# A change to a kernel

A Trainium2 kernel in Tile for eight cores. Each change is traced through the code before it is run; then its result is given, and at the end why.

## The inputs

From the reference program:

~~~python
D_MODEL = 2048
BATCH = 1
SEQ = 256
DEPTH = 2
GRID_W = 64
CTX_LEN = 256
HEAD_DIM = 128
H_A = 4
WIN_H = 8
WIN_W = 16
H_B = 8
KV_B = 2
H_C = 4
DC = HEAD_DIM // 2
Q_BLOCK = 128
ROPE_THETA = 10000.0
EPS = 1e-6
A_W = H_A * HEAD_DIM
B_QW = H_B * HEAD_DIM
B_KW = KV_B * HEAD_DIM
C_W = H_C * HEAD_DIM
GATE_W = 3 * D_MODEL
SPLITS = (A_W, A_W, A_W, A_W, B_QW, B_KW, B_KW, B_QW, C_W, C_W, C_W, C_W, GATE_W)
N_IN = sum(SPLITS)
kernel_name = "hybrid_natten_gqa_diffattn_prefix_dit"
_drawn_inputs = setup_float32
def setup_float32(seed: int = 0) -> dict:
    key = jax.random.key(0)
    ks = jax.random.split(key, 24)
    f32 = jnp.float32
    sd = D_MODEL ** -0.5
    def nrm(k, shape, s):
        return jax.random.normal(k, shape, f32) * s
    return {
        "x": nrm(ks[0], (BATCH, SEQ, D_MODEL), 1.0),
        "c": nrm(ks[1], (BATCH, D_MODEL), 1.0),
        "ctx": nrm(ks[2], (BATCH, CTX_LEN, D_MODEL), 1.0),
        "c_ctx": nrm(ks[3], (D_MODEL,), 1.0),
        "norm_w": 1.0 + nrm(ks[4], (DEPTH, D_MODEL), 0.02),
        "w_ada": nrm(ks[5], (DEPTH, D_MODEL, 3 * D_MODEL), 0.5 * sd),
        "b_ada": nrm(ks[6], (DEPTH, 3 * D_MODEL), 0.01),
        "w_in": nrm(ks[7], (DEPTH, D_MODEL, N_IN), sd),
        "b_gate": nrm(ks[8], (DEPTH, GATE_W), 0.01),
        "rpb": nrm(ks[9], (DEPTH, H_A, 2 * WIN_H - 1, 2 * WIN_W - 1), 0.02),
        "q_norm_w": 1.0 + nrm(ks[10], (DEPTH, HEAD_DIM), 0.02),
        "k_norm_w": 1.0 + nrm(ks[11], (DEPTH, HEAD_DIM), 0.02),
        "lam_q1": nrm(ks[12], (DEPTH, DC), 0.1),
        "lam_k1": nrm(ks[13], (DEPTH, DC), 0.1),
        "lam_q2": nrm(ks[14], (DEPTH, DC), 0.1),
        "lam_k2": nrm(ks[15], (DEPTH, DC), 0.1),
        "subln_w": 1.0 + nrm(ks[16], (DEPTH, HEAD_DIM), 0.02),
        "w_bo_a": nrm(ks[17], (DEPTH, A_W, D_MODEL), A_W ** -0.5),
        "w_bo_b": nrm(ks[18], (DEPTH, B_QW, D_MODEL), B_QW ** -0.5),
        "w_bo_c": nrm(ks[19], (DEPTH, C_W, D_MODEL), C_W ** -0.5),
        "w_out": nrm(ks[20], (DEPTH, D_MODEL, D_MODEL), sd),
        "final_norm_w": 1.0 + nrm(ks[21], (D_MODEL,), 0.02),
    }
def setup_float32(seed=0):
    import zlib
    import numpy as np
    out = dict(_drawn_inputs(seed))
    spreads = {}
    factors = {'norm_w': 8.0,
     'b_ada': 8.0,
     'b_gate': 8.0,
     'rpb': 8.0,
     'q_norm_w': 8.0,
     'k_norm_w': 8.0,
     'lam_q1': 7.184,
     'lam_k1': 5.605,
     'lam_q2': 6.353,
     'lam_k2': 8.0,
     'subln_w': 8.0,
     'final_norm_w': 2.763}
    for name, (base, spread) in spreads.items():
        noise = np.random.default_rng([zlib.crc32(name.encode()), seed]).standard_normal(out[name].shape)
        drawn = base * np.exp(spread * noise) if base else spread * noise
        out[name] = __import__('jax').numpy.asarray(drawn.astype(out[name].dtype))
    for name, factor in factors.items():
        out[name] = (out[name] * factor).astype(out[name].dtype)
    return out
def setup_inputs():
    return {k: jnp.asarray(v).astype(jnp.bfloat16) for k, v in setup_float32(0).items()}
~~~

## The kernel

This version passes the check below.

~~~python
import math
import numpy as np
import concourse.bass as bass
import concourse.tile as tile
from concourse import mybir
BF = mybir.dt.bfloat16
F16 = mybir.dt.float16
F32 = mybir.dt.float32
I32 = mybir.dt.int32
AF = mybir.ActivationFunctionType
OP = mybir.AluOpType
AX = mybir.AxisListType
GROUP = [list(range(8))]
EPS = 1e-6
ENGINES = [mybir.EngineType.PE, mybir.EngineType.SP, mybir.EngineType.Activation, mybir.EngineType.DVE, mybir.EngineType.Pool]
def input_shard_spec():
    return {}
def _tables():
    pos = np.arange(256)
    row, col = (pos // 64).astype(np.float32), (pos % 64).astype(np.float32)
    def angles(rot):
        n = rot // 4
        inv = (10000.0 ** (-np.arange(n, dtype=np.float32) / n)).astype(np.float32)
        return np.concatenate([row[:, None] * inv, col[:, None] * inv], -1)
    ab, ac = angles(128), angles(64)
    cos_b = np.concatenate([np.cos(ab)] * 2, -1)
    sin_b = np.concatenate([-np.sin(ab), np.sin(ab)], -1)
    cos_c = np.concatenate([np.cos(ac)] * 4, -1)
    sin_c = np.concatenate([-np.sin(ac), np.sin(ac)] * 2, -1)
    t = np.zeros((8, 128, 4, 2, 128), np.float32)
    s = np.zeros((8, 128, 8), np.float32)
    m = np.zeros((8, 128, 256), np.float32)
    c = np.arange(64)
    st = np.clip(c - 8, 0, 48)
    inwin = (c[None] >= st[:, None]) & (c[None] < st[:, None] + 16)
    wmask = np.where(inwin, 0.0, -1e30).astype(np.float32)
    wmask = np.tile(wmask, (2, 4))
    for p in range(8):
        is_c = p >= 4
        tabs = [cos_c if is_c else np.ones_like(cos_c), sin_c if is_c else np.zeros_like(sin_c), cos_b, sin_b]
        for i, a in enumerate(tabs):
            t[p, :, i] = a.reshape(2, 128, 128).transpose(1, 0, 2)
        lo = np.arange(128) < 64
        if is_c:
            s[p, :, 0] = np.where(lo, 64 ** -0.5, 0)
            s[p, :, 1] = np.where(lo, 0, 64 ** -0.5)
        else:
            s[p, :, 0] = 128 ** -0.5
            s[p, :, 1] = 128 ** -0.5
            m[p] = wmask
        s[p, :, 2] = 1.0 if is_c else 0.0
        s[p, :, 3] = 0.0 if is_c else 1.0
    return t.reshape(8, 128, 1024), s, m
def kernel(tc, ins, outs):
    from contextlib import ExitStack
    with ExitStack() as es:
        es.enter_context(tc.manual_schedule(engines=set(ENGINES)))
        _body(tc, ins, outs, es)
def _body(tc, ins, outs, es):
    import ml_dtypes
    nc = tc.nc
    out = outs[0]
    V, S, G, T, SP = nc.vector, nc.scalar, nc.gpsimd, nc.tensor, nc.sync
    pid = SP.partition_id()
    grp = SP.snap(pid // 4)
    hd = SP.snap(pid % 4)
    tabs_np, sc_np, mask_np = _tables()
    d_tab = nc.inline_tensor(tabs_np, name="c_tab")
    d_sc = nc.inline_tensor(sc_np, name="c_sc")
    d_mask = nc.inline_tensor(mask_np.astype(ml_dtypes.bfloat16), name="c_mask")
    cp = es.enter_context(tc.sbuf_pool(name="cp", bufs=1))
    wp = es.enter_context(tc.sbuf_pool(name="wp", bufs=1))
    ap_ = es.enter_context(tc.sbuf_pool(name="act", bufs=1))
    tp = es.enter_context(tc.sbuf_pool(name="tmp", bufs=2))
    pacc = es.enter_context(tc.psum_pool(name="pacc", bufs=4))
    ptr = es.enter_context(tc.psum_pool(name="ptr", bufs=2))
    psc = es.enter_context(tc.psum_pool(name="psc", bufs=2))
    def acc(n=512):
        return pacc.tile([128, n], F32, tag="acc", name="acc")
    def ptile(dt=F32, n=512):
        return ptr.tile([128, n], dt, tag="tr", name="tr")
    def after(inst, dep, why):
        tc.add_manual_dep(inst.ins, dep.ins.name, mybir.DependencyInfo(
            mybir.DependencyClass.Sync, mybir.DependencyReason.DATA), reason=why)
    chain = []
    IN_FLIGHT = 3.4
    def wdma(dst, src, paced=True, dep=None):
        n = 1
        for d in src.shape:
            n *= d
        cost = max(0.36, n * 2 / 333e3 * (2 if src.shape[-1] < 256 else 1))
        i = SP.dma_start(out=dst, in_=src)
        if dep is not None:
            after(i, dep, "order")
        if paced:
            tot = 0.0
            for prev, c in reversed(chain):
                if tot >= IN_FLIGHT:
                    after(i, prev, "pace")
                    break
                tot += c
        chain.append((i, cost))
        return i
    w_in, w_ada = ins["w_in"], ins["w_ada"]
    ident_t = cp.tile([128, 128], F32, name="ident")
    ident = ident_t[:]
    V.memset(ident, 1.0)
    ones_f = cp.tile([128, 128], F32, name="ones_f")
    V.memset(ones_f[:], 1.0)
    G.affine_select(out=ident, in_=ident, pattern=[[1, 128]], compare_op=OP.is_equal, fill=0.0, base=0, channel_multiplier=-1)
    warm = cp.tile([128, 1], F32, name="warm")
    rows0 = cp.tile([32, 128], BF, name="rows0")
    SP.dma_start(out=rows0[0:16, :], in_=ins["c"].rearrange("o (k p) -> (o k) p", p=128))
    SP.dma_start(out=rows0[16:32, :], in_=ins["c_ctx"].rearrange("(k p) -> k p", p=128))
    S.activation(warm[:], ones_f[:, 0:1], AF.Tanh)
    ada_w = {}
    def load_ada(l, parts, paced, first=False):
        src = w_ada[l].rearrange("(k p) n -> p k n", p=128)
        for j in parts:
            for h in range(2):
                t = (wp.tile([128, 8, 256], BF, name="ada", tag="wg%d_%d" % (j, h)) if first
                     else ap_.tile([128, 8, 256], BF, name="ada", tag="adas%d" % h))
                wdma(t[:], src[:, 8 * h:8 * h + 8, bass.ds(pid * 256 + 2048 * j, 256)], paced)
                ada_w[l, j, h] = t
    xT = ap_.tile([128, 2, 512], F32, name="xT")
    xown = ap_.tile([128, 4, 256], BF, name="xown", tag="qT0_1")
    for t in range(4):
        srcd = (ins["ctx"] if t < 2 else ins["x"])[0, (t % 2) * 128:(t % 2) * 128 + 128, bass.ds(pid * 256, 256)]
        wdma(xown[:, t, :], srcd, False)
    load_ada(0, (1,), False, first=True)
    rows1 = cp.tile([14, 256], BF, name="rows1")
    own_s = bass.ds(pid * 256, 256)
    SP.dma_start(out=rows1[0:6, :], in_=ins["b_ada"].rearrange("l (j n) -> (l j) n", j=3)[:, own_s])
    SP.dma_start(out=rows1[6:12, :], in_=ins["b_gate"].rearrange("l (j n) -> (l j) n", j=3)[:, own_s])
    SP.dma_start(out=rows1[12:14, :], in_=ins["norm_w"][:, own_s])
    rows2 = cp.tile([2, 128], BF, name="rows2")
    SP.dma_start(out=rows2[:], in_=ins["subln_w"][:, :])
    load_ada(0, (0,), True, first=True)
    identb = cp.tile([128, 128], BF, name="identb")
    identh = cp.tile([128, 128], F16, name="identh")
    V.tensor_copy(identb[:], ident)
    V.tensor_copy(identh[:], ident)
    ones_b = cp.tile([128, 1], BF, name="ones_b")
    V.memset(ones_b[:], 1.0)
    def rsqrt(dst, v, n, between=None):
        yi = tp.tile([128, n], I32, tag="rsq_i%d" % n, name="yi")
        y = tp.tile([128, n], F32, tag="rsq_y%d" % n, name="y")
        t = tp.tile([128, n], F32, tag="rsq_t%d" % n, name="t")
        V.tensor_scalar(yi[:], v.bitcast(I32), 1, None, op0=OP.logical_shift_right)
        V.tensor_scalar(y[:].bitcast(I32), yi[:], -1.0, float(0x5F1FFFF9), op0=OP.mult, op1=OP.add)
        c0 = 0.703952253
        for it, (a, b) in enumerate(((-c0, c0 * 2.38924456), (-0.5, 1.5))):
            V.tensor_tensor(t[:], y[:], y[:], op=OP.mult)
            if between:
                between()
            V.scalar_tensor_tensor(t[:], t[:], a, v, op0=OP.mult, op1=OP.mult)
            if between:
                between()
            V.scalar_tensor_tensor(dst if it else y[:], t[:], b, y[:], op0=OP.add, op1=OP.mult)
    def allgather(dst, src, *, pattern="R p f -> S p R f"):
        with tc.collective(replica_groups=GROUP, shared_outs=[dst], sems=1) as cc:
            (recv,) = cc.sems
            inc = cc.remote_dma_broadcast_einops(dst, src, remote_sem=recv, repeat=pattern)
            cc.wait_inc(recv, inc, acquire=[dst])
    def interleave(filler, steps, ratio=1):
        for _ in steps:
            for _ in range(ratio):
                next(filler, None)
    def drain_gen(g):
        for _ in g:
            pass
    p0 = ptile(BF, 64)
    T.transpose(p0[:, 0:32], rows0[:], identb[0:32, 0:32])
    vec0 = cp.tile([128, 32], F32, name="vec0")
    V.tensor_copy(vec0[:], p0[:, 0:32])
    csilu = cp.tile([128, 32], F32, name="csilu")
    cth = cp.tile([128, 32], F32, name="cth")
    S.activation(cth[:], vec0[:], AF.Tanh, scale=0.5)
    V.scalar_tensor_tensor(csilu[:], cth[:], 1.0, vec0[:], op0=OP.add, op1=OP.mult)
    cvec = cp.tile([128, 16, 4], F16, name="cvec")
    for i in range(2):
        cs = csilu[:, 16 * i:16 * i + 16]
        V.tensor_scalar(cvec[:, :, 2 * i], cs, 0.5, None, op0=OP.mult)
        V.scalar_tensor_tensor(cvec[:, :, 2 * i + 1], cs, 0.5, cvec[:, :, 2 * i], op0=OP.mult, op1=OP.subtract)
    ada_out = {}
    def ada_cols(l, js):
        for j in js:
            pt = ptile(F32, 16)
            for b in range(2):
                for k in range(16):
                    T.matmul(pt[:, 4 * b:4 * b + 4], ada_w[l, j, k // 8][:, k % 8, b * 128:(b + 1) * 128], cvec[:, k, :],
                             start=k == 0, stop=k == 15)
            o = cp.tile([128, 2, 2], F32, name="ada_%d_%d" % (l, j))
            V.tensor_reduce(o[:], pt[:, 0:8].rearrange("p (b i h) -> p b i h", b=2, i=2), axis=AX.X, op=OP.add)
            bia = vec1[:, 0:28].rearrange("p (b n) -> p b n", b=2)[:, :, 3 * l + j:3 * l + j + 1].to_broadcast([128, 2, 2])
            V.tensor_tensor(o[:], o[:], bia, op=OP.add)
            ada_out[l, j] = o
            yield
    def amul(dst, l):
        nw = vec1[:, 0:28].rearrange("p (b n) -> p b n", b=2)[:, :, 12 + l:13 + l].to_broadcast([128, 2, 2])
        return V.scalar_tensor_tensor(dst.rearrange("p (b i) -> p b i", b=2), ada_out[l, 1][:], 1.0, nw,
                                      op0=OP.add, op1=OP.mult)
    ss0 = cp.tile([128, 4], F32, name="ss0")
    sall0 = cp.tile([128, 8, 4], F32, name="sall_0")
    rstd0 = cp.tile([128, 4], F32, name="rstd0")
    rb0 = [ap_.tile([128, 256], F32, name="rb0_%d" % i, tag="sz%d" % i) for i in range(2)]
    def bcast_cols(cols):
        n = cols.shape[1]
        ps = ptile(F32, 256)
        for i in range(n):
            dgt = tp.tile([128, 128], F32, tag="dgt", name="dgt", bufs=4)
            V.tensor_scalar(dgt[:], ident, cols[:, i:i + 1], None, op0=OP.mult)
            T.matmul(ps[:, i * 128:(i + 1) * 128], ones_f[:], dgt[:], start=True, stop=True)
        return ps
    def own_T():
        for b in range(2):
            pt = ptile(BF, 512)
            for t in range(4):
                T.transpose(pt[:, t * 128:(t + 1) * 128], xown[:, t, b * 128:(b + 1) * 128], identb[:])
            V.tensor_copy(xT[:, b, :], pt[:])
    own_T()
    for t in range(4):
        jk = tp.tile([128, 256], BF, tag="w1k", name="jk", bufs=4)
        S.activation(jk[:], xown[:, t, :], AF.Square, accum_out=ss0[:, t:t + 1])
    allgather(sall0[:], ss0[:])
    tot0 = tp.tile([128, 4], F32, tag="tot", name="tot0")
    V.tensor_reduce(tot0[:], sall0[:].rearrange("p r f -> p f r"), axis=AX.X, op=OP.add)
    V.tensor_scalar(tot0[:], tot0[:], 1.0 / 2048, EPS, op0=OP.mult, op1=OP.add)
    rsqrt(rstd0[:], tot0[:], 4)
    def row0(s):
        V.tensor_copy(rb0[s][:], bcast_cols(rstd0[:, 2 * s:2 * s + 2])[:, 0:256])
    row0(0)
    p1 = ptile(BF, 32)
    for b in range(2):
        T.transpose(p1[:, 14 * b:14 * b + 14], rows1[:, 128 * b:128 * b + 128], identb[0:14, 0:14])
    T.transpose(p1[:, 28:30], rows2[:], identb[0:2, 0:2])
    vec1 = cp.tile([128, 30], F32, name="vec1")
    V.tensor_copy(vec1[:], p1[:, 0:30])
    bgh = cp.tile([128, 2, 6], F32, name="bgh")
    V.tensor_scalar(bgh[:], vec1[:, 0:28].rearrange("p (b n) -> p b n", b=2)[:, :, 6:12], 0.5, None, op0=OP.mult)
    drain_gen(ada_cols(0, (1, 0)))
    a0 = cp.tile([128, 4], F32, name="a0")
    c_done = amul(a0[:], 0)
    w_qkv, w_z, w_g, w_bo, w_o = {}, {}, {}, {}, {}
    NCH = [(0, 2), (2, 4), (4, 8), (8, 12), (12, 16)]
    chunk_of = {k: i for i, (a, b) in enumerate(NCH) for k in range(a, b)}
    def wq(k, a, b):
        i = chunk_of[k]
        return w_qkv[i][:, k - NCH[i][0], a:b]
    def load_qkv(l, chunks, dep=None, parts=(0, 1, 2, 3, 4, 5)):
        src = w_in[l].rearrange("(k p) n -> p k n", p=128)
        base = pid * 128 + grp * 4096
        offs = [base, 2048 + pid * 128, base + 512, 3072 + grp * 128, base + 1024, 3328 + grp * 128]
        for i in chunks:
            a, b = NCH[i]
            if 0 in parts:
                w_qkv[i] = wp.tile([128, b - a, 768], BF, name="wqkv", tag="wqkv%d" % i)
            for g in parts:
                wdma(w_qkv[i][:, :, g * 128:(g + 1) * 128], src[:, a:b, bass.ds(offs[g], 128)], dep=dep)
    def load_z(l):
        src = w_in[l].rearrange("(k p) n -> p k n", p=128)
        for h in range(2):
            w_z[h] = wp.tile([128, 8, 256], BF, name="wz", tag="wz%d" % h)
            for i, o in enumerate([pid * 128 + grp * 4096 + 1536, 3584 + pid * 128]):
                wdma(w_z[h][:, :, i * 128:(i + 1) * 128], src[:, 8 * h:8 * h + 8, bass.ds(o, 128)])
    def load_g(l, js):
        src = w_in[l].rearrange("(k p) n -> p k n", p=128)
        for j in js:
            for h in range(2):
                w_g[j, h] = wp.tile([128, 8, 256], BF, name="wg", tag="wg%d_%d" % (j, h))
                wdma(w_g[j, h][:], src[:, 8 * h:8 * h + 8, bass.ds(6656 + 2048 * j + pid * 256, 256)])
    def load_o(l):
        col = bass.ds(pid * 256, 256)
        def kp(n):
            return ins[n][l].rearrange("(k p) n -> p k n", p=128)[:, :, col]
        for h in range(2):
            w_bo[h] = wp.tile([128, 8, 256], BF, name="wbo", tag="wbo%d" % h)
            w_o[h] = wp.tile([128, 8, 256], BF, name="wo", tag="wo%d" % h)
        wdma(w_bo[0][:, 0:4, :], kp("w_bo_a"))
        wdma(w_bo[0][:, 4:8, :], kp("w_bo_c"))
        wdma(w_bo[1][:], kp("w_bo_b"))
        for h in range(2):
            wdma(w_o[h][:], kp("w_out")[:, 8 * h:8 * h + 8, :])
    QK, VV = (0, 1, 2, 3), (4, 5)
    load_qkv(0, (0, 1), parts=QK)
    h_hi = [ap_.tile([128, 16, 256], F16, name="hhi%d" % s, tag="hhi%d" % s) for s in range(2)]
    h_lo = [ap_.tile([128, 16, 256], F16, name="hlo%d" % s, tag="ex%d" % (2 + s)) for s in range(2)]
    hown = [ap_.tile([128, 2, 2, 256], F16, name="hown%d" % s, tag="tmq%d" % s) for s in range(2)]
    def own_h(s):
        t32 = []
        for b in range(2):
            c_ = 2 * b + 1 - s
            t32.append(tp.tile([128, 256], F32, tag="w1k", name="t32", bufs=4))
            V.scalar_tensor_tensor(t32[b][:], xT[:, b, 256 * s:256 * s + 256], a0[:, c_:c_ + 1], rb0[s][:],
                                   op0=OP.mult, op1=OP.mult)
        sh = [ada_out[0, 0][:, b, 1 - s:2 - s] for b in range(2)]
        for b in range(2):
            S.activation(hown[s][:, 0, b, :], t32[b][:], AF.Identity, bias=sh[b])
        for b in range(2):
            last = V.scalar_tensor_tensor(hown[s][:, 1, b, :], t32[b][:], sh[b], hown[s][:, 0, b, :],
                                          op0=OP.add, op1=OP.subtract)
        dst = [h[s][:].rearrange("p (r b) t -> p r (b t)", b=2) for h in (h_hi, h_lo)]
        with tc.collective(replica_groups=GROUP, shared_outs=dst, sems=2) as cc:
            inc = [cc.remote_dma_broadcast_einops(dst[i], hown[s][:, i].rearrange("p b t -> p (b t)"), remote_sem=cc.sems[i],
                                                  repeat="R p f -> S p R f") for i in range(2)]
            for i in range(2):
                cc.wait_inc(cc.sems[i], inc[i], acquire=[dst[i]])
        return last
    lo_done = own_h(0)
    row0(1)
    load_qkv(0, (2,), dep=lo_done, parts=QK)
    load_qkv(0, (3, 4), parts=QK)
    scl = cp.tile([128, 8], F32, name="scl")
    wdma(scl[:], d_sc[bass.ds(pid, 1), :, :].rearrange("o p n -> (o p) n"))
    m1, m2, f_c, f_a = (scl[:, i:i + 1] for i in range(4))
    qkw = cp.tile([128, 2, 2, 128], BF, name="qkw")
    for i, n in enumerate(("q_norm_w", "k_norm_w")):
        wdma(qkw[:, i], ins[n].rearrange("l d -> (l d)").unsqueeze(0).to_broadcast([128, 256]).rearrange("p (l d) -> p l d", l=2))
    lamt = cp.tile([128, 4, 2, 64], BF, name="lamt")
    for i, n in enumerate(("lam_q1", "lam_k1", "lam_q2", "lam_k2")):
        wdma(lamt[:, i], ins[n].rearrange("l d -> (l d)").unsqueeze(0).to_broadcast([128, 128]).rearrange("p (l d) -> p l d", l=2))
    load_qkv(0, range(5), parts=VV)
    def prep(l, s, pss, tmaj, has_q=True, between=None):
        nq = 2 if has_q else 1
        n = 2 * nq
        srcs = [p.rearrange("p (q h d) -> p q h d", q=nq, h=2) for p in pss]
        ss = tp.tile([128, 4], F32, tag="sqs", name="sqs")
        for tt in range(2):
            for q in range(nq):
                jk = tp.tile([128, 128], BF, tag="sqj", name="sqj")
                S.activation(jk[:], srcs[tt][:, q, 1, :], AF.Square, accum_out=ss[:, tt * nq + q:tt * nq + q + 1])
        v = tp.tile([128, 4], F32, tag="sqv", name="sqv")
        if s == 0:
            for tt in range(2):
                S.copy(tmaj[:, tt, 0:nq, 0, :], srcs[tt][:, :, 0, :])
        else:
            t1 = [tp.tile([128, 2, 2, 128], F32, tag="rt1", name="rt1", bufs=1) for tt in range(1)]
        V.tensor_scalar(v[:, 0:n], ss[:, 0:n], 1.0 / 128, EPS, op0=OP.mult, op1=OP.add)
        rs = tp.tile([128, 4], F32, tag="sqr", name="sqr")
        rsqrt(rs[:, 0:n], v[:, 0:n], n, between)
        for tt in range(2):
            src, dst = srcs[tt], tmaj[:, tt]
            if s == 0:
                for q in range(nq):
                    V.scalar_tensor_tensor(dst[:, q, 1, :], src[:, q, 1, :], rs[:, tt * nq + q:tt * nq + q + 1],
                                           qkw[:, q + 2 - nq, l, :], op0=OP.mult, op1=OP.mult)
                continue
            cs = tab[:, :, tt, :]
            qb = tp.tile([128, 2, 128], F32, tag="w1k", name="qb", bufs=4)
            for q in range(2):
                V.scalar_tensor_tensor(qb[:, q, :], src[:, q, 1, :], rs[:, 2 * tt + q:2 * tt + q + 1], qkw[:, q, l, :],
                                       op0=OP.mult, op1=OP.mult)
            if tt:
                t1 = [tp.tile([128, 2, 2, 128], F32, tag="rt1", name="rt1", bufs=1)]
            t2 = tp.tile([128, 2, 2, 128], F32, tag="rt2", name="rt2", bufs=1)
            t1 = t1[0]
            ca = cs[:, 0, :].unsqueeze(1).to_broadcast([128, 2, 128])
            cb = cs[:, 2, :].unsqueeze(1).to_broadcast([128, 2, 128])
            for a in range(2):
                sb_ = cs[:, 3, 64 * a:64 * a + 64].unsqueeze(1).to_broadcast([128, 2, 64])
                G.tensor_tensor(t2[:, :, 1, 64 * a:64 * a + 64], qb[:, :, 64 * (1 - a):64 * (1 - a) + 64], sb_, op=OP.mult)
            V.tensor_tensor(t1[:, :, 0, :], src[:, :, 0, :], ca, op=OP.mult)
            for a in range(2):
                sc_ = cs[:, 1, :].rearrange("p (m a j) -> p m a j", m=2, a=2)[:, :, a, :]
                for q in range(2):
                    xi = src[:, q, 0, :].rearrange("p (m a j) -> p m a j", m=2, a=2)[:, :, 1 - a, :]
                    xo = t2[:, q, 0, :].rearrange("p (m a j) -> p m a j", m=2, a=2)[:, :, a, :]
                    V.tensor_tensor(xo, xi, sc_, op=OP.mult)
            V.tensor_tensor(t1[:, :, 1, :], qb[:], cb, op=OP.mult)
            V.tensor_tensor(dst, t1[:], t2[:], op=OP.add)
    def heads_T(l, tmaj, qT, kT, ko, has_q=True):
        hl = l == 0
        dt = F32 if hl else F16
        idn = ident if hl else identh[:]
        nq = 2 if has_q else 1
        for q in range(nq):
            isk = q == nq - 1
            for h in range(2):
                pt = ptile(dt, 256)
                for tt in range(2):
                    T.transpose(pt[:, tt * 128:(tt + 1) * 128], tmaj[:, tt, q, h, :], idn)
                if not isk:
                    S.copy(qT[:, h, 0, :], pt[:])
                    if hl:
                        V.tensor_tensor(qT[:, h, 1, :], pt[:], qT[:, h, 0, :], op=OP.subtract)
                else:
                    lst = [(0, m1), (1, m2)] if h == 0 else [(2, 128 ** -0.5)]
                    for i, sc in lst:
                        d = kT[:, i, 0, ko:ko + 256]
                        S.activation(d, pt[:], AF.Copy, scale=sc)
                        if hl:
                            V.scalar_tensor_tensor(kT[:, i, 1, ko:ko + 256], pt[:], sc, d, op0=OP.mult, op1=OP.subtract)
                yield
    def scores(l, s, qt, m, qT, kT, nk):
        ps = psc.tile([128, 512], F32, tag="sc", name="sc")
        h = 0 if m < 2 else 1
        terms = [(0, 0), (1, 0), (0, 1)] if l == 0 else [(0, 0)]
        bia = s == 1 and m == 0
        for i, (a, b) in enumerate(terms):
            T.matmul(ps[:, 0:nk], qT[:, h, a, qt * 128:(qt + 1) * 128], kT[:, m, b, 0:nk],
                     start=i == 0, stop=(i == len(terms) - 1) and not bia)
        if bia:
            T.matmul(ps[:, 256:512], identb[:], bias[l][:, qt, :], start=False, stop=True)
        return ps
    def softmax(ps, nk, tag):
        mx = tp.tile([128, 1], F32, tag="mx", name="mx", bufs=6)
        V.tensor_reduce(mx[:], ps[:, 0:nk], axis=AX.X, op=OP.max, negate=True)
        pe = tp.tile([128, 512], F16, tag="pe" + tag, name="pe")
        sm = tp.tile([128, 1], F32, tag="sm", name="sm", bufs=6)
        S.activation(pe[:, 0:nk], ps[:, 0:nk], AF.Exp, bias=mx[:], accum_out=sm[:])
        return pe, sm
    def recip(sm):
        r = tp.tile([128, 1], F32, tag="rs", name="rs", bufs=6)
        V.reciprocal(r[:], sm[:])
        return r
    def transpose_p(pn, nk, eng):
        pt = ptile(F16, 512)
        for j in range(nk // 128):
            T.transpose(pt[:, j * 128:(j + 1) * 128], pn[:, j * 128:(j + 1) * 128], identh[:])
        o = tp.tile([128, 512], F16, tag="pT", name="pT", bufs=3)
        if eng is S:
            S.copy(o[:, 0:nk], pt[:, 0:nk])
        else:
            V.tensor_copy(o[:, 0:nk], pt[:, 0:nk])
        return o
    def attend(l, s, qt, qT, kT, vt, szt, omine):
        nk = 512 if s else 256
        nj = nk // 128
        qs = slice(qt * 128, (qt + 1) * 128)
        pe1, s1 = softmax(scores(l, s, qt, 0, qT, kT, nk), nk, "1")
        pe2, s2 = softmax(scores(l, s, qt, 1, qT, kT, nk), nk, "2")
        yield
        pe3, s3 = softmax(scores(l, s, qt, 2, qT, kT, nk), nk, "3")
        r1, r2 = recip(s1), recip(s2)
        rl = tp.tile([128, 1], F32, tag="rl", name="rl")
        V.tensor_tensor(rl[:], r2[:], neglam[l][:], op=OP.mult)
        V.tensor_scalar(pe2[:, 0:nk], pe2[:, 0:nk], rl[:], None, op0=OP.mult)
        pa = tp.tile([128, 512], F16, tag="pa", name="pa")
        V.scalar_tensor_tensor(pa[:, 0:nk], pe1[:, 0:nk], r1[:], pe2[:, 0:nk], op0=OP.mult, op1=OP.add)
        yield
        r3 = recip(s3)
        V.tensor_scalar(pe3[:, 0:nk], pe3[:, 0:nk], r3[:], None, op0=OP.mult)
        yield
        pT = transpose_p(pa, nk, S)
        pT3 = transpose_p(pe3, nk, V)
        yield
        yield
        pv = acc(128)
        for j in range(nj):
            T.matmul(pv[:, 0:128], pT[:, j * 128:(j + 1) * 128], vt[j // 2][:, j % 2, 0:128], start=j == 0, stop=j == nj - 1)
        jk = tp.tile([128, 128], BF, tag="sqj", name="sqj")
        st = tp.tile([128, 3], F32, tag="ost", name="ost")
        S.activation(jk[:], pv[:, 0:128], AF.Square, accum_out=st[:, 0:1])
        pvs = tp.tile([128, 128], F32, tag="pvs", name="pvs", bufs=1)
        S.copy(pvs[:], pv[:, 0:128])
        pv3 = acc(128)
        for j in range(nj):
            T.matmul(pv3[:, 0:128], vt[j // 2][:, j % 2, 128:256], pT3[:, j * 128:(j + 1) * 128], start=j == 0, stop=j == nj - 1)
        V.scalar_tensor_tensor(omine[:, 1, qs], pv3[:, 0:128], 0.5, szt[:, 1, qs], op0=OP.mult, op1=OP.mult)
        yield
        V.tensor_scalar(st[:, 1:2], st[:, 0:1], 1.0 / 128, EPS, op0=OP.mult, op1=OP.add)
        rsqrt(st[:, 2:3], st[:, 1:2], 1)
        V.tensor_scalar(st[:, 2:3], st[:, 2:3], f_c, f_a, op0=OP.mult, op1=OP.add)
        on = tp.tile([128, 128], F16, tag="on", name="on")
        V.tensor_scalar(on[:], pvs[:], st[:, 2:3], None, op0=OP.mult)
        yield
        yield
        pt = ptile(F16, 128)
        T.transpose(pt[:], on[:], identh[:])
        V.scalar_tensor_tensor(omine[:, 0, qs], pt[:], subw[l][:], szt[:, 0, qs], op0=OP.mult, op1=OP.mult)
    def both(a, b, lag=3):
        a, b = iter(a), iter(b)
        live = [True, True]
        n = 0
        while any(live):
            for i, g in enumerate((a, b)):
                if live[i] and (i == 0 or n >= lag or not live[0]):
                    try:
                        next(g)
                        yield
                    except StopIteration:
                        live[i] = False
            n += 1
    def silu_z(s, h, szt):
        for b in range(2):
            ps = acc()
            for k in range(16):
                T.matmul(ps[:, 0:256], w_z[k // 8][:, k % 8, b * 128:(b + 1) * 128], h[:, k, :], start=k == 0, stop=k == 15)
                if k % 8 == 7 and k < 15:
                    yield
            th = tp.tile([128, 256], F32, tag="w1k", name="zth", bufs=4)
            S.activation(th[:], ps[:, 0:256], AF.Tanh, scale=0.5)
            V.scalar_tensor_tensor(szt[:, b, :], th[:], 1.0, ps[:, 0:256], op0=OP.add, op1=OP.mult)
            yield
    def gate_blocks(l, todo, tg):
        for j, b, s in todo:
            h = h_hi[s]
            ps = acc()
            for k in range(16):
                T.matmul(ps[:, 0:256], w_g[j, k // 8][:, k % 8, b * 128:(b + 1) * 128], h[:, k, :], start=k == 0, stop=k == 15)
                if k % 8 == 7 and k < 15:
                    yield
            S.activation(tg[s][:, j, b, :], ps[:, 0:256], AF.Tanh, scale=0.5, bias=bgh[:, b, 3 * l + j:3 * l + j + 1])
            yield
    def merge_y(oall, tg, ymine, t0, n):
        for b in range(2):
            tmp = []
            for j, wi, feats in ((0, 0, [(r, 0, r) for r in range(4)]),
                                 (2, 0, [(4 + r, 0, 4 + r) for r in range(4)]),
                                 (1, 1, [(r, 1, r) for r in range(8)])):
                ps = acc()
                for i, (r, which, kk) in enumerate(feats):
                    T.matmul(ps[:, 0:n], w_bo[wi][:, kk, b * 128:(b + 1) * 128], oall[:, r, which, :],
                             start=i == 0, stop=i == len(feats) - 1)
                t = tp.tile([128, 256], F32, tag="w1k", name="ym", bufs=4)
                V.scalar_tensor_tensor(t[:, 0:n], tg[:, j, b, t0:t0 + n], 1.0, ps[:, 0:n], op0=OP.add, op1=OP.mult)
                tmp.append(t)
            V.tensor_tensor(tmp[0][:, 0:n], tmp[0][:, 0:n], tmp[1][:, 0:n], op=OP.add)
            V.tensor_tensor(ymine[:, b, :], tmp[0][:, 0:n], tmp[2][:, 0:n], op=OP.add)
            yield
    def ag3(dst, src):
        allgather(dst.rearrange("p r a t -> p r (a t)"), src.rearrange("p a t -> p (a t)"))
    def qk_ctx_units(l, s, tmj, head, between=None):
        pq = [acc(), acc()]
        order = [(k, 0) for k in range(head)] + [(k, 1) for k in range(head)]
        order += [(k, i) for k in range(head, 16) for i in range(2)]
        for n, (k, i) in enumerate(order):
            for tt in range(2):
                T.matmul(pq[tt][:], (h_hi, h_lo)[i][s][:, k, tt * 128:(tt + 1) * 128], wq(k, 0, 512),
                         start=n == 0, stop=n == 31)
            if n % 2:
                yield
        prep(l, s, [pq[0][:], pq[1][:]], tmj, between=between)
    def v_units(s, v):
        for tt in range(2):
            pvv = acc(256)
            for k in range(16):
                T.matmul(pvv[:, 0:256], h_hi[s][:, k, tt * 128:(tt + 1) * 128], wq(k, 512, 768), start=k == 0, stop=k == 15)
                if k % 8 == 7 and k < 15:
                    yield
            S.copy(v[:, tt, :], pvv[:, 0:256])
            yield
    kT0 = ap_.tile([128, 3, 2, 512], F16, name="kT0", tag="kT0")
    v0 = [ap_.tile([128, 2, 256], F16, name="v0_%d" % s, tag="v%d" % s) for s in range(2)]
    qT0 = [ap_.tile([128, 2, 2, 256], F16, name="qT0_%d" % s, tag="qT0_%d" % s) for s in range(2)]
    sz = [ap_.tile([128, 2, 256], F32, name="sz%d" % s, tag="sz%d" % s) for s in range(2)]
    tg = [ap_.tile([128, 3, 2, 256], F16, name="tg%d" % s) for s in range(2)]
    omine = [ap_.tile([128, 2, 256], F16, name="omine%d" % s, tag="om%d" % s) for s in range(2)]
    ymine = [ap_.tile([128, 2, 256], F16, name="ymine%d" % s, tag="ym%d" % s) for s in range(2)]
    tmc0 = ap_.tile([128, 2, 2, 2, 128], F32, name="tm0_0", tag="tmq0")
    load_z(0)
    load_ada(0, (2,), True)
    tab = cp.tile([128, 4, 2, 128], F32, name="tab")
    wdma(tab[:], d_tab[bass.ds(pid, 1), :, :].rearrange("o p (i t d) -> p (o i) t d", i=4, t=2))
    wmask = cp.tile([128, 256], BF, name="wmask")
    wdma(wmask[:], d_mask[bass.ds(pid, 1), :, :].rearrange("o p n -> (o p) n"))
    rp_s = nc.dram_tensor("rpb_scratch", [2, 7, 64, 128], BF)
    bias = [cp.tile([128, 2, 256], BF, name="bias%d" % l) for l in range(2)]
    pads = []
    for l in range(2):
        pad = cp.tile([7, 128], BF, name="pad%d" % l)
        V.memset(pad[:], 0.0)
        SP.dma_start(out=pad[:, 48:79], in_=ins["rpb"][l, bass.ds(hd, 1), 4:11, :].rearrange("o r c -> (o r) c"))
        pads.append(pad)
    load_g(0, (0,))
    for l in range(2):
        wdma(rp_s[l], pads[l][:].unsqueeze(1).to_broadcast([7, 64, 128]))
    load_g(0, (1,))
    for l in range(2):
        for qt in range(2):
            for r2 in range(2):
                r = 2 * qt + r2
                base = rp_s[l, 3 - r:7 - r]
                src = bass.AP(tensor=base.tensor, offset=base.offset + 63, ap=[[127, 64], [64 * 128, 4], [1, 64]])
                wdma(bias[l][64 * r2:64 * r2 + 64, qt, :].rearrange("p (j k) -> p j k", j=4), src)
    load_ada(1, (1,), True)
    load_g(0, (2,))
    fw = cp.tile([128, 256], BF, name="fw")
    load_o(0)
    load_ada(1, (0,), True)
    load_ada(1, (2,), True)
    wdma(fw[:], ins["final_norm_w"][bass.ds(pid * 256, 256)].unsqueeze(0).to_broadcast([128, 256]))
    neglam, subw = [], []
    exl = [None, None]
    def lam_a():
        for l in range(2):
            pr = tp.tile([128, 2, 64], F32, tag="lamp", name="lamp", bufs=1)
            V.tensor_tensor(pr[:], lamt[:, 0::2, l, :], lamt[:, 1::2, l, :], op=OP.mult)
            sm = tp.tile([128, 2], F32, tag="lams", name="lams")
            V.tensor_reduce(sm[:], pr[:], axis=AX.X, op=OP.add)
            exl[l] = tp.tile([128, 2], F32, tag="lame", name="lame")
            S.activation(exl[l][:], sm[:], AF.Exp)
    def lam_b():
        for l in range(2):
            neglam.append(cp.tile([128, 1], F32, name="neglam%d" % l))
            subw.append(cp.tile([128, 1], F32, name="subw%d" % l))
        li = [0.8 - 0.6 * math.exp(-0.3 * l) for l in range(2)]
        for l in range(2):
            V.tensor_tensor(neglam[l][:], exl[l][:, 1:2], exl[l][:, 0:1], op=OP.subtract)
        for l in range(2):
            V.tensor_scalar(subw[l][:], vec1[:, 28 + l:29 + l], 0.5 * (1 - li[l]), f_c, op0=OP.mult, op1=OP.mult)
        for l in range(2):
            V.tensor_scalar(neglam[l][:], neglam[l][:], -li[l], f_c, op0=OP.add, op1=OP.mult)
        for l in range(2):
            V.scalar_tensor_tensor(subw[l][:], f_a, 0.5, subw[l][:], op0=OP.mult, op1=OP.add)
    def add_mask():
        for l in range(2):
            for qt in range(2):
                V.scalar_tensor_tensor(bias[l][:, qt, :], bias[l][:, qt, :], f_a, wmask[:], op0=OP.mult, op1=OP.add)
    for u, _ in enumerate(qk_ctx_units(0, 0, tmc0, 4)):
        if u == 12:
            lam_a()
        if u == 14:
            lam_b()
            own_h(1)
    drain_gen(v_units(0, v0[0]))
    tmx0 = ap_.tile([128, 2, 2, 2, 128], F32, name="tm0_1", tag="tmq1")
    ad = [ada_cols(0, (2,)), ada_cols(1, (1,)), ada_cols(1, (0,)), ada_cols(1, (2,))]
    def fill_c():
        zc = silu_z(0, h_hi[0], sz[0])
        for u, _ in enumerate(qk_ctx_units(0, 1, tmx0, 8)):
            yield
            if u in (5, 6, 7, 8):
                next(zc)
                yield
            if u in (9, 13):
                drain_gen(ad.pop(0))
        yield from v_units(1, v0[1])
        add_mask()
        yield from silu_z(1, h_hi[1], sz[1])
    def c_steps():
        yield from heads_T(0, tmc0, qT0[0], kT0, 0)
        yield from both(attend(0, 0, 0, qT0[0], kT0, v0, sz[0], omine[0]),
                        attend(0, 0, 1, qT0[0], kT0, v0, sz[0], omine[0]))
    fc = fill_c()
    for _ in range(5):
        next(fc)
    interleave(fc, c_steps())
    oall = [ap_.tile([128, 8, 2, 256], F16, name="oall%d" % s, tag="ex%d" % s) for s in range(2)]
    ag3(oall[0][:], omine[0][:])
    drain_gen(fc)
    load_qkv(1, range(5))
    load_z(1)
    qT0x = ap_.tile([128, 2, 2, 256], F16, name="qT0x", tag="qT0_1")
    yall = [ap_.tile([128, 8, 2, 256], F16, name="yall%d" % s, tag="ex%d" % (2 + s)) for s in range(2)]
    g0 = cp.tile([128, 2, 2], F32, name="g0h")
    V.tensor_scalar(g0[:], ada_out[0, 2][:], 0.5, None, op0=OP.mult)
    a1 = cp.tile([128, 4], F32, name="a1")
    hmine = [ap_.tile([128, 2, 256], F16, name="hmine%d" % s, tag="hm%d" % s) for s in range(2)]
    smine = [cp.tile([128, 2], F32, name="smine%d" % s) for s in range(2)]
    sall = [cp.tile([128, 8, 2], F32, name="sall%d" % s) for s in range(2)]
    rst = [cp.tile([128, 2], F32, name="rst%d" % s) for s in range(2)]
    def x_steps(l, tmx, qT, kT, v):
        yield from heads_T(l, tmx, qT, kT, 256)
        yield from both(attend(l, 1, 0, qT, kT, v, sz[1], omine[1]),
                        attend(l, 1, 1, qT, kT, v, sz[1], omine[1]))
    def rstd_of(every, rs):
        tot = tp.tile([128, 2], F32, tag="tot", name="tot")
        V.tensor_reduce(tot[:], every[:].rearrange("p r f -> p f r"), axis=AX.X, op=OP.add)
        V.tensor_scalar(tot[:], tot[:], 1.0 / 2048, EPS, op0=OP.mult, op1=OP.add)
        rsqrt(rs[:], tot[:], 2)
    def res_out(s):
        sq = tp.tile([128, 2, 256], BF, tag="w1k", name="sqx", bufs=4)
        for b in range(2):
            ps = acc()
            for k in range(16):
                T.matmul(ps[:, 0:256], w_o[k // 8][:, k % 8, b * 128:(b + 1) * 128], yall[s][:, k // 2, k % 2, :],
                         start=k == 0, stop=k == 15)
                if k == 7:
                    yield
            xs = xT[:, b, 256 * s:256 * s + 256]
            V.scalar_tensor_tensor(xs, ps[:, 0:256], g0[:, b, 1 - s:2 - s], xs, op0=OP.mult, op1=OP.add)
            S.activation(sq[:, b, :], xs, AF.Square)
            yield
        pss = ptile(F32, 16)
        for tt in range(2):
            for b in range(2):
                T.matmul(pss[:, tt:tt + 1], sq[:, b, tt * 128:(tt + 1) * 128], ones_b[:], start=b == 0, stop=b == 1)
        V.tensor_copy(smine[s][:], pss[:, 0:2])
        allgather(sall[s][:], smine[s][:])
    def send_h(s):
        rstd_of(sall[s], rst[s])
        yield
        rb = bcast_cols(rst[s][:])
        for b in range(2):
            hx = tp.tile([128, 256], F32, tag="w1k", name="hx", bufs=4)
            c_ = 2 * b + 1 - s
            V.scalar_tensor_tensor(hx[:], xT[:, b, 256 * s:256 * s + 256], a1[:, c_:c_ + 1], rb[:, 0:256],
                                   op0=OP.mult, op1=OP.mult)
            S.activation(hmine[s][:, b, :], hx[:], AF.Identity, bias=ada_out[1, 0][:, b, 1 - s:2 - s])
        allgather(h_hi[s][:].rearrange("p (r b) t -> p r (b t)", b=2), hmine[s][:].rearrange("p b t -> p (b t)"))
    def fill_x():
        for u, _ in enumerate(gate_blocks(0, [(j, b, 0) for j in range(3) for b in range(2)], tg)):
            if u in (3, 9):
                drain_gen(ad.pop(0))
            if u == 9:
                amul(a1[:], 1)
            yield
        yield from merge_y(oall[0], tg[0], ymine[0], 0, 256)
        ag3(yall[0][:], ymine[0][:])
        yield from gate_blocks(0, [(0, b, 1) for b in range(2)], tg)
        yield from res_out(0)
        yield from gate_blocks(0, [(1, 0, 1)], tg)
        yield from send_h(0)
        yield from gate_blocks(0, [(1, 1, 1), (2, 0, 1), (2, 1, 1)], tg)
    fx = fill_x()
    interleave(fx, x_steps(0, tmx0, qT0x, kT0, v0))
    ag3(oall[1][:], omine[1][:])
    drain_gen(fx)
    load_g(1, range(3))
    drain_gen(merge_y(oall[1], tg[1], ymine[1], 0, 256))
    ag3(yall[1][:], ymine[1][:])
    xres = ap_.tile([128, 2, 256], F32, name="xres", tag="qT0_0")
    gb = ap_.tile([128, 256], F32, name="gb")
    kT1 = ap_.tile([128, 3, 1, 512], F16, name="kT1", tag="kT0")
    qT1 = ap_.tile([128, 2, 1, 256], F16, name="qT1", tag="qT0_1")
    v1 = [ap_.tile([128, 2, 256], F16, name="v1_%d" % s, tag="v%d" % s) for s in range(2)]
    tmc = ap_.tile([128, 2, 1, 2, 128], F16, name="tmc", tag="tmq0")
    tmx = ap_.tile([128, 2, 2, 2, 128], F16, name="tmx", tag="tmq1")
    pc = [acc(), acc()]
    def kv_c(tt):
        for k in range(16):
            T.matmul(pc[tt][:], h_hi[0][:, k, tt * 128:(tt + 1) * 128], wq(k, 256, 768), start=k == 0, stop=k == 15)
        S.copy(v1[0][:, tt, :], pc[tt][:, 256:512])
    kv_c(0)
    drain_gen(res_out(1))
    kv_c(1)
    prep(1, 0, [p[:, 0:256] for p in pc], tmc, has_q=False)
    sh1 = send_h(1)
    next(sh1)
    for tt in range(2):
        pt = ptile(F32, 256)
        for b in range(2):
            T.transpose(pt[:, b * 128:(b + 1) * 128], xT[:, b, 256 + tt * 128:256 + tt * 128 + 128], ident)
        V.tensor_copy(xres[:, tt, :], pt[:])
    drain_gen(sh1)
    load_o(1)
    gps = bcast_cols(ada_out[1, 2][:, :, 0])
    V.tensor_scalar(gb[:], gps[:], 0.5, None, op0=OP.mult)
    drain_gen(heads_T(1, tmc, None, kT1, 0, has_q=False))
    pq = [acc(), acc()]
    for k in range(16):
        for tt in range(2):
            T.matmul(pq[tt][:], h_hi[1][:, k, tt * 128:(tt + 1) * 128], wq(k, 0, 512), start=k == 0, stop=k == 15)
    prep(1, 1, [pq[0][:], pq[1][:]], tmx)
    drain_gen(v_units(1, v1[1]))
    def fill1():
        yield from silu_z(1, h_hi[1], sz[1])
        yield from gate_blocks(1, [(j, b, 1) for j in range(3) for b in range(2)], tg)
    f1 = fill1()
    interleave(f1, x_steps(1, tmx, qT1, kT1, v1))
    ag3(oall[1][:], omine[1][:])
    drain_gen(f1)
    yq = [ap_.tile([128, 2, 128], F16, name="yq%d" % i, tag="hm%d" % i) for i in range(2)]
    yaq = [ap_.tile([128, 8, 2, 128], F16, name="yaq%d" % i, tag="ex%d" % (2 + i)) for i in range(2)]
    fall = [ap_.tile([128, 8, 256], F16, name="fall%d" % i, tag="hhi%d" % i) for i in range(2)]
    for i in range(2):
        drain_gen(merge_y(oall[1][:, :, :, i * 128:(i + 1) * 128], tg[1], yq[i], i * 128, 128))
        ag3(yaq[i][:], yq[i][:])
    fin = ap_.tile([128, 2, 256], F16, name="fin", tag="ym0")
    xf = ap_.tile([128, 2, 256], F32, name="xf", tag="sz0")
    fss = cp.tile([128, 2], F32, name="fss")
    fsa = cp.tile([128, 8, 2], F32, name="fsa")
    rsf = cp.tile([128, 2], F32, name="rsf")
    for tt in range(2):
        ps = acc(256)
        for k in range(16):
            T.matmul(ps[:, 0:256], yaq[tt][:, k // 2, k % 2, :], w_o[k // 8][:, k % 8, :], start=k == 0, stop=k == 15)
        V.tensor_tensor(xf[:, tt, :], ps[:, 0:256], gb[:], op=OP.mult)
        V.tensor_tensor(xf[:, tt, :], xf[:, tt, :], xres[:, tt, :], op=OP.add)
        jf = tp.tile([128, 256], F32, name="jf", tag="w1k", bufs=4)
        S.activation(jf[:], xf[:, tt, :], AF.Square, accum_out=fss[:, tt:tt + 1])
        V.tensor_tensor(fin[:, tt, :], xf[:, tt, :], fw[:], op=OP.mult)
        allgather(fall[tt][:], fin[:, tt, :])
    allgather(fsa[:], fss[:])
    rstd_of(fsa, rsf)
    for tt in range(2):
        ot = ap_.tile([128, 8, 256], BF, name="ot%d" % tt, tag="adas%d" % tt)
        V.tensor_scalar(ot[:], fall[tt][:], rsf[:, tt:tt + 1], None, op0=OP.mult)
        SP.dma_start(out=out[0, tt * 128:(tt + 1) * 128, :], in_=ot[:].rearrange("p r n -> p (r n)"))
~~~

## The check

Each version is built for the chip and then run in the instruction-level simulator with its race detector on. The run must end, and the outputs must be finite and agree with the reference within bounds. A version can fail by a data race, a semaphore race, a deadlock, NaN or inf, wrong values, a read of memory that it has not written, or a refusal by the build. The simulator fills memory that was never written with NaN and refuses most reads of bytes that still belong to an earlier tile. Tile gives a tile its slot at its first write; tiles of one tag take their slots in the order in which the code first writes them, while other ready work may be reordered; a deadlock over slots is found when the kernel is built.

## Change 1, to the kernel above

~~~diff
--- before.py
+++ after.py
@@ -162,10 +162,13 @@
             (recv,) = cc.sems
             inc = cc.remote_dma_broadcast_einops(dst, src, remote_sem=recv, repeat=pattern)
             cc.wait_inc(recv, inc, acquire=[dst])
-    def interleave(filler, steps, ratio=1):
+    def interleave(filler, steps, ratio=1.0):
+        due = 0.0
         for _ in steps:
-            for _ in range(ratio):
+            due += ratio
+            while due >= 1.0:
                 next(filler, None)
+                due -= 1.0
     def drain_gen(g):
         for _ in g:
             pass
@@ -481,24 +484,24 @@
                     except StopIteration:
                         live[i] = False
             n += 1
-    def silu_z(s, h, szt):
+    def silu_z(s, h, szt, g=8):
         for b in range(2):
             ps = acc()
             for k in range(16):
                 T.matmul(ps[:, 0:256], w_z[k // 8][:, k % 8, b * 128:(b + 1) * 128], h[:, k, :], start=k == 0, stop=k == 15)
-                if k % 8 == 7 and k < 15:
+                if k % g == g - 1 and k < 15:
                     yield
             th = tp.tile([128, 256], F32, tag="w1k", name="zth", bufs=4)
             S.activation(th[:], ps[:, 0:256], AF.Tanh, scale=0.5)
             V.scalar_tensor_tensor(szt[:, b, :], th[:], 1.0, ps[:, 0:256], op0=OP.add, op1=OP.mult)
             yield
-    def gate_blocks(l, todo, tg):
+    def gate_blocks(l, todo, tg, g=8):
         for j, b, s in todo:
             h = h_hi[s]
             ps = acc()
             for k in range(16):
                 T.matmul(ps[:, 0:256], w_g[j, k // 8][:, k % 8, b * 128:(b + 1) * 128], h[:, k, :], start=k == 0, stop=k == 15)
-                if k % 8 == 7 and k < 15:
+                if k % g == g - 1 and k < 15:
                     yield
             S.activation(tg[s][:, j, b, :], ps[:, 0:256], AF.Tanh, scale=0.5, bias=bgh[:, b, 3 * l + j:3 * l + j + 1])
             yield
@@ -515,7 +518,8 @@
                 t = tp.tile([128, 256], F32, tag="w1k", name="ym", bufs=4)
                 V.scalar_tensor_tensor(t[:, 0:n], tg[:, j, b, t0:t0 + n], 1.0, ps[:, 0:n], op0=OP.add, op1=OP.mult)
                 tmp.append(t)
-            V.tensor_tensor(tmp[0][:, 0:n], tmp[0][:, 0:n], tmp[1][:, 0:n], op=OP.add)
+                if j == 2:
+                    V.tensor_tensor(tmp[0][:, 0:n], tmp[0][:, 0:n], tmp[1][:, 0:n], op=OP.add)
             V.tensor_tensor(ymine[:, b, :], tmp[0][:, 0:n], tmp[2][:, 0:n], op=OP.add)
             yield
     def ag3(dst, src):
@@ -578,7 +582,6 @@
     fw = cp.tile([128, 256], BF, name="fw")
     load_o(0)
     load_ada(1, (0,), True)
-    load_ada(1, (2,), True)
     wdma(fw[:], ins["final_norm_w"][bass.ds(pid * 256, 256)].unsqueeze(0).to_broadcast([128, 256]))
     neglam, subw = [], []
     exl = [None, None]
@@ -632,19 +635,13 @@
         yield from heads_T(0, tmc0, qT0[0], kT0, 0)
         yield from both(attend(0, 0, 0, qT0[0], kT0, v0, sz[0], omine[0]),
                         attend(0, 0, 1, qT0[0], kT0, v0, sz[0], omine[0]))
-    fc = fill_c()
-    for _ in range(5):
-        next(fc)
-    interleave(fc, c_steps())
-    oall = [ap_.tile([128, 8, 2, 256], F16, name="oall%d" % s, tag="ex%d" % s) for s in range(2)]
-    ag3(oall[0][:], omine[0][:])
-    drain_gen(fc)
     load_qkv(1, range(5))
     load_z(1)
+    load_ada(1, (2,), True)
+    oall = [ap_.tile([128, 8, 2, 256], F16, name="oall%d" % s, tag="ex%d" % s) for s in range(2)]
     qT0x = ap_.tile([128, 2, 2, 256], F16, name="qT0x", tag="qT0_1")
     yall = [ap_.tile([128, 8, 2, 256], F16, name="yall%d" % s, tag="ex%d" % (2 + s)) for s in range(2)]
     g0 = cp.tile([128, 2, 2], F32, name="g0h")
-    V.tensor_scalar(g0[:], ada_out[0, 2][:], 0.5, None, op0=OP.mult)
     a1 = cp.tile([128, 4], F32, name="a1")
     hmine = [ap_.tile([128, 2, 256], F16, name="hmine%d" % s, tag="hm%d" % s) for s in range(2)]
     smine = [cp.tile([128, 2], F32, name="smine%d" % s) for s in range(2)]
@@ -691,22 +688,33 @@
         allgather(h_hi[s][:].rearrange("p (r b) t -> p r (b t)", b=2), hmine[s][:].rearrange("p b t -> p (b t)"))
     def fill_x():
         for u, _ in enumerate(gate_blocks(0, [(j, b, 0) for j in range(3) for b in range(2)], tg)):
-            if u in (3, 9):
+            if u == 3:
                 drain_gen(ad.pop(0))
-            if u == 9:
                 amul(a1[:], 1)
             yield
         yield from merge_y(oall[0], tg[0], ymine[0], 0, 256)
         ag3(yall[0][:], ymine[0][:])
         yield from gate_blocks(0, [(0, b, 1) for b in range(2)], tg)
+        V.tensor_scalar(g0[:], ada_out[0, 2][:], 0.5, None, op0=OP.mult)
         yield from res_out(0)
-        yield from gate_blocks(0, [(1, 0, 1)], tg)
+        yield from gate_blocks(0, [(1, b, 1) for b in range(2)], tg)
         yield from send_h(0)
-        yield from gate_blocks(0, [(1, 1, 1), (2, 0, 1), (2, 1, 1)], tg)
-    fx = fill_x()
-    interleave(fx, x_steps(0, tmx0, qT0x, kT0, v0))
+        for u, _ in enumerate(gate_blocks(0, [(2, b, 1) for b in range(2)], tg)):
+            yield
+    def fill_all():
+        yield from fill_c()
+        yield from fill_x()
+    def steps_c():
+        yield from c_steps()
+        ag3(oall[0][:], omine[0][:])
+    fa = fill_all()
+    for _ in range(5):
+        next(fa)
+    interleave(fa, steps_c())
+    interleave(fa, x_steps(0, tmx0, qT0x, kT0, v0), 1.2)
     ag3(oall[1][:], omine[1][:])
-    drain_gen(fx)
+    drain_gen(fa)
+    drain_gen(ad.pop(0))
     load_g(1, range(3))
     drain_gen(merge_y(oall[1], tg[1], ymine[1], 0, 256))
     ag3(yall[1][:], ymine[1][:])
@@ -743,11 +751,13 @@
         for tt in range(2):
             T.matmul(pq[tt][:], h_hi[1][:, k, tt * 128:(tt + 1) * 128], wq(k, 0, 512), start=k == 0, stop=k == 15)
     prep(1, 1, [pq[0][:], pq[1][:]], tmx)
-    drain_gen(v_units(1, v1[1]))
     def fill1():
-        yield from silu_z(1, h_hi[1], sz[1])
-        yield from gate_blocks(1, [(j, b, 1) for j in range(3) for b in range(2)], tg)
+        yield from v_units(1, v1[1])
+        yield from silu_z(1, h_hi[1], sz[1], 4)
+        yield from gate_blocks(1, [(j, b, 1) for j in range(3) for b in range(2)], tg, 4)
     f1 = fill1()
+    for _ in range(6):
+        next(f1)
     interleave(f1, x_steps(1, tmx, qT1, kT1, v1))
     ag3(oall[1][:], omine[1][:])
     drain_gen(f1)
@@ -759,8 +769,8 @@
         ag3(yaq[i][:], yq[i][:])
     fin = ap_.tile([128, 2, 256], F16, name="fin", tag="ym0")
     xf = ap_.tile([128, 2, 256], F32, name="xf", tag="sz0")
-    fss = cp.tile([128, 2], F32, name="fss")
-    fsa = cp.tile([128, 8, 2], F32, name="fsa")
+    fss = [cp.tile([128, 1], F32, name="fss%d" % i) for i in range(2)]
+    fsa = [cp.tile([128, 8, 1], F32, name="fsa%d" % i) for i in range(2)]
     rsf = cp.tile([128, 2], F32, name="rsf")
     for tt in range(2):
         ps = acc(256)
@@ -769,12 +779,20 @@
         V.tensor_tensor(xf[:, tt, :], ps[:, 0:256], gb[:], op=OP.mult)
         V.tensor_tensor(xf[:, tt, :], xf[:, tt, :], xres[:, tt, :], op=OP.add)
         jf = tp.tile([128, 256], F32, name="jf", tag="w1k", bufs=4)
-        S.activation(jf[:], xf[:, tt, :], AF.Square, accum_out=fss[:, tt:tt + 1])
+        S.activation(jf[:], xf[:, tt, :], AF.Square, accum_out=fss[tt][:])
         V.tensor_tensor(fin[:, tt, :], xf[:, tt, :], fw[:], op=OP.mult)
-        allgather(fall[tt][:], fin[:, tt, :])
-    allgather(fsa[:], fss[:])
-    rstd_of(fsa, rsf)
+        with tc.collective(replica_groups=GROUP, shared_outs=[fall[tt][:], fsa[tt][:]], sems=2) as cc:
+            inc = [cc.remote_dma_broadcast_einops(d, x, remote_sem=cc.sems[i], repeat="R p f -> S p R f")
+                   for i, (d, x) in enumerate(((fsa[tt][:], fss[tt][:]), (fall[tt][:], fin[:, tt, :])))]
+            for i, d in enumerate((fsa[tt][:], fall[tt][:])):
+                cc.wait_inc(cc.sems[i], inc[i], acquire=[d])
     for tt in range(2):
+        tot = tp.tile([128, 1], F32, tag="totf", name="totf")
+        V.tensor_reduce(tot[:], fsa[tt][:].rearrange("p r f -> p f r"), axis=AX.X, op=OP.add)
+        V.tensor_scalar(tot[:], tot[:], 1.0 / 2048, EPS, op0=OP.mult, op1=OP.add)
+        rsqrt(rsf[:, tt:tt + 1], tot[:], 1)
         ot = ap_.tile([128, 8, 256], BF, name="ot%d" % tt, tag="adas%d" % tt)
-        V.tensor_scalar(ot[:], fall[tt][:], rsf[:, tt:tt + 1], None, op0=OP.mult)
-        SP.dma_start(out=out[0, tt * 128:(tt + 1) * 128, :], in_=ot[:].rearrange("p r n -> p (r n)"))
+        V.tensor_scalar(ot[:, 0:5], fall[tt][:, 0:5], rsf[:, tt:tt + 1], None, op0=OP.mult)
+        S.activation(ot[:, 5:8], fall[tt][:, 5:8], AF.Copy, scale=rsf[:, tt:tt + 1])
+        for a, b in ((0, 5), (5, 8)):
+            SP.dma_start(out=out[0, tt * 128:(tt + 1) * 128, a * 256:b * 256], in_=ot[:, a:b].rearrange("p r n -> p (r n)"))
~~~

### Trace

1. Hunks, in order.
 - `interleave`: integer `ratio` becomes a float accumulator `due`.
 - `silu_z`, `gate_blocks`: yield spacing becomes `g`.
 - `merge_y`: the first add moves inside the `j` loop (tag `w1k`, 4 slots).
 - `load_ada(1, (2,), True)` moves later (tags `adas0`, `adas1`, one slot each).
 - The run of `fc` is removed. `load_qkv(1, range(5))` and `load_z(1)` (tags `wqkv0..4`, `wz0..1`) now stand before any filler trip.
 - The `g0` write moves into `fill_x`, and the order of `ad.pop` changes.
 - `fill_all` and `steps_c` join the phases.
 - `fill1` takes in `v_units`, with 6 trips ahead.
 - The tail uses `fss`/`fsa` lists, one collective with two semaphores, and a split output.

2. `interleave` with 1.0: each step adds 1.0, makes one `next`, and leaves 0, as before. With 1.2: `due` is 1.2 (one call, 0.2 left), then 1.4, 1.6, 1.8, then about 2.0, which gives two calls or one depending on rounding. Only the interleaving moves. `next(filler, None)` tolerates exhaustion, and `drain_gen(fa)` finishes the rest.

3. `silu_z` and `gate_blocks` with `g=4` yield at k=3, 7, 11, while k=15 is excluded by `k < 15`. The group stays `start=k == 0, stop=k == 15` in its own `acc` tile. The matmul operands are the same.

4. `merge_y`: the `j` order is 0, 2, 1. At `j == 2`, `tmp` holds two tiles, so `tmp[0]+tmp[1]` is the same sum as before. The third goes in at `j == 1`. The values are equal.

5. Moved loads: which weights does the filler read? `fill_c` is a generator function, so its body runs only at `next(fa)`. It calls `qk_ctx_units(0, 1, tmx0, 8)`, whose matmul reads `wq(k, 0, 512)`. `wq` looks up `w_qkv[i]` at that moment. Before the first `next(fa)`, `load_qkv(1, range(5))` has run `w_qkv[i] = wp.tile(...)` for i=0..4, with layer 1 sources. So the layer 0 x projection names the layer 1 tiles. `v_units(1, v0[1])` does the same through `wq(k, 512, 768)`, and `silu_z(0, ...)` and `silu_z(1, ...)` take `w_z[h]` from `load_z(1)`. In the old order `drain_gen(fc)` came before both loads. If the run ends, layer 0's x stream and all its z gates use the wrong layer's matrices.

6. Does the run end? The layer 1 tiles must first land. SP issues, in code order: `load_ada(0, (2,))`, ..., `load_ada(1, (1,))`, `load_g(0, (2,))`, `load_o(0)`, `load_ada(1, (0,))`, `fw`, then `load_qkv(1)`. The non-`first` ada tiles use `tag="adas%d" % h` in pool `act` with `bufs=1`. So (1,1) needs the slot of (0,2), and (1,0) needs the slot of (1,1).

7. Who releases (0,2)? Its reader is `ada_cols(0, (2,))`, which is `ad[0]`. It is drained in `fill_c` at `u in (9, 13)`: (0,2) at u=9 and (1,1) at u=13. The unit u is counted after its matmuls are emitted, so u=0..9 has already put 10 units (20 entries of `order`, 40 matmuls) on TensorE. With `head=8`, `order` begins with (0..7, 0), then (0..7, 1), then (8,0),(8,1),(9,0),(9,1). These read chunks 0..2 and the start of chunk 3, all of layer 1.

8. The chain on TensorE: the first filler matmul reads `wq(0, 0, 512)` of layer 1, so it waits for `load_qkv(1)` chunk 0. Behind it in the code order of `manual_schedule(engines=set(ENGINES))` stand the `ada_cols(0, (2,))` matmuls. The chain on SP: `load_qkv(1)` stands behind `load_ada(1, (1,))`, which waits for those `ada_cols` matmuls. That is a closed cycle: TensorE waits for the DMA, and the DMA queue waits for TensorE.

9. Could an SP reorder escape by issuing `load_qkv(1)` earlier? Pacing is a recorded Sync edge. For the first chunk 0 DMA, walking back: `fw` 0.36, ada (1,0) h1 1.57, h0 1.57, total 3.5 ≥ 3.4, so the edge goes to the `w_o` half 1 load. That one walks back over `w_o` half 0 (1.57), `w_bo[1]` (1.57) and the `w_bo_c` part (0.79), 3.93, to the `w_bo_a` part. That in turn walks over `load_g(0,(2,))` (3.15) and ada (1,1) h1, 4.7, to ada (1,1) h0. So the dependency on (1,1), and through its slot on (0,2)'s readers, holds by explicit edges. Only TensorE running `ada_cols` ahead of the filler matmuls would break the cycle. `manual_schedule(engines=set(ENGINES))` keeps TensorE in code order, and the code places the filler matmuls first.

10. Was the same wait harmless before? In the old code the filler read layer 0 tiles, loaded before `load_ada(1, (1,))`. TensorE could reach u=9 and u=13 and free both slots without anything behind them on SP. The cycle is new.

11. Remaining places. `load_ada(1, (2,), True)` after `load_z(1)` waits for `ada_cols(1, (0,))`, now popped at u=3 of `fill_x`. Its own reader is the final `drain_gen(ad.pop(0))`, four pops in all for four entries. `amul(a1[:], 1)` follows (1,1) and (1,0), both drained by then. `g0` is written before `res_out(0)` reads it, and `ada_out[0, 2]` exists from `fill_c`.

12. `fill1`: `v_units` yields 2 per `tt`, 4 in all, so 6 trips finish `v1[1]` and begin `silu_z` before `attend` reads it.

13. Tail: `fsa[tt]` [128,8,1] takes `fss[tt]` under `sems[0]` and `fall[tt]` takes `fin` under `sems[1]`, each with its own `wait_inc`. The split at 5 covers columns 0..1280 and 1280..2048. ScalarE `AF.Copy` with a per-partition scale works on SBUF operands. Nothing here fails first.

14. Weighing: wrong layer weights are certain if execution gets past the loads, but the loads cannot land before TensorE passes the matmuls that need them. The wait cycle of steps 6 to 9 is met first, so a deadlock is forecast, with wrong values as the fallback if the scheduler moved `ada_cols` ahead.

Verdict before the run: it deadlocks (chance of passing: 2 in 100).

### Result

The version deadlocked.

~~~text
concourse.bass_interp.DeadlockException: Deadlock detected!
Tile ada_429 (needed by I-430, InstDMACopy from kernel.py::92) is waiting for a slot of tag 'adas0' of pool 'act' (bufs=1); all of that tag's slots are held by ada_395.
If the tiles on a line above must be live at the same time, raise bufs= for their tag or give some of them another tag.
Core 0, ins I-432, InstDMACopy from kernel.py::92 deadlocked waiting for instruction I-430, InstDMACopy from kernel.py::92 to start in instruction I-432
Core 0, ins I-434, InstDMACopy from kernel.py::92 deadlocked waiting for instruction I-432, InstDMACopy from kernel.py::92 to start in instruction I-434
Core 0, ins I-445, InstDMACopy from kernel.py::92 deadlocked waiting for instruction I-434, InstDMACopy from kernels/tile_own_11afd18a171
~~~

## Trying a fix

Steps 5 to 9 found it. ada_395 is (0,2) half 0; ada_429, written by I-430, is (1,1) half 0, and I-432 and I-434 queue behind it. The three layer 1 loads must follow fill_c's last weight read, inside fill_all, keeping the phases joined.

~~~diff
--- before.py
+++ after.py
@@ -636,7 +636,4 @@
         yield from both(attend(0, 0, 0, qT0[0], kT0, v0, sz[0], omine[0]),
                         attend(0, 0, 1, qT0[0], kT0, v0, sz[0], omine[0]))
-    load_qkv(1, range(5))
-    load_z(1)
-    load_ada(1, (2,), True)
     oall = [ap_.tile([128, 8, 2, 256], F16, name="oall%d" % s, tag="ex%d" % s) for s in range(2)]
     qT0x = ap_.tile([128, 2, 2, 256], F16, name="qT0x", tag="qT0_1")
@@ -704,4 +701,7 @@
     def fill_all():
         yield from fill_c()
+        load_qkv(1, range(5))
+        load_z(1)
+        load_ada(1, (2,), True)
         yield from fill_x()
     def steps_c():
~~~

The filler now reads layer 0 tiles, so TensorE reaches both ada_cols drains and SP goes on. fill_c has 28 yields and steps_c takes 5 + 20 trips, so merge_y still follows the gather into oall[0]. load_ada(1, (2,), True) waits only for ada_cols(1, (0,)) at u == 3, whose weights were loaded earlier. The main risk left is the untested tail, with its one-column fss gathers. Chance of passing: 87 in 100.

The patched version passed the check.

The run confirms that the deadlock is gone and that the joined phases and one-column `fss` gathers pass the check, though no chip ran it. The patch cures the fault: the layer 1 loads again follow every layer 0 read of `fill_c` in the code. "waits only" is false, since `if paced:` adds an edge. "three layer 1 loads must follow" is false for `load_ada(1, (2,), True)`: the first kernel had it before the filler, another possible place.

## Why change 1 failed

The deciding rule is in the code: where `manual_schedule` keeps the engines in code order, a load into a bufs=1 slot must not wait for a reader that stands behind work needing a later load on the same queue. Before the change `drain_gen(fc)` stood ahead of `load_qkv(1, range(5))` and `load_z(1)`, so the generator looked up layer 0 tiles, already loaded, and its own matmuls could free the slot.

On a chip. The build stops while the instructions are being ordered, so no program exists and nothing reaches a chip.

The trace in hindsight. The forecast was right. Steps 6 to 9 decided it: the one slot of `adas0`, its reader at u=9, and the layer 1 tiles read first. Step 1 is wrong that the order of `ad.pop` changes: every call is still `ad.pop(0)`, so the entries leave in the same order, and only the place of the last pop moves, from u == 9 in `fill_x` to after `drain_gen(fa)`.

The recount agrees: 20 entries and 40 matmuls at u=9, and pace sums of about 3.5, 3.93 and 4.7.

The result settles two doubts, over an SP reorder in step 9 and over `ada_cols` moving ahead in step 14: neither opened the cycle. The recorded pace edges had already closed the first.

The wrong layer weights of step 5 were never reached in the failing version. The patched version does not have them, because `fill_c` is exhausted before the loads rebind `w_qkv` and `w_z`. Its pass also bears out steps 11 to 13, which found no fault in the later places.

To carry over. When a load that rebinds a shared weight dictionary is moved ahead of a generator, check which tiles the generator's body will look up when it runs. Check also whether an earlier DMA on the same queue waits for a slot, here the only one of a bufs=1 tag, that only that generator's later matmuls release.
